# A change to a kernel

A Trainium2 kernel in Tile. Each change is traced through the code before it is run; then its result is given, and at the end why.

## The inputs

From the reference program:

~~~python
D_MODEL = 1024
BATCH = 1
SEQ = 1024
DEPTH = 1
GRID_W = 64
CTX_LEN = 256
N_DIR = 2
N_BRANCH = 2
EPS = 1e-6
LRU_WIDTH = 1024
LRU_HEADS = 16
LRU_HEAD_DIM = LRU_WIDTH // LRU_HEADS
LRU_CONV = 4
LRU_C = 8.0
SSD_INNER = 2 * D_MODEL
SSD_HEAD_DIM = 64
SSD_HEADS = SSD_INNER // SSD_HEAD_DIM
SSD_GROUPS = 4
SSD_STATE = 128
SSD_CONV = 4
SSD_CHUNK = 128
SSD_CONV_DIM = SSD_INNER + 2 * SSD_GROUPS * SSD_STATE
FFN_DIM = 2816
FFN_CONV = 3
IN_SIZES = (LRU_WIDTH, LRU_WIDTH, SSD_INNER, SSD_CONV_DIM, N_DIR * SSD_HEADS, N_BRANCH * D_MODEL)
IN_DIM = 2 * LRU_WIDTH + SSD_INNER + SSD_CONV_DIM + N_DIR * SSD_HEADS + N_BRANCH * D_MODEL
kernel_name = "hybrid_rglru_ssd_convffn_dit"
~~~

The reference program's inputs, by name, type and shape:

~~~text
x: float32 [1, 1024, 1024]
c: float32 [1, 1024]
ctx: float32 [1, 256, 1024]
c_ctx: float32 [1024]
ada_w: float32 [1, 1024, 6144]
ada_b: float32 [1, 6144]
norm_mix_w: float32 [1, 1024]
norm_ffn_w: float32 [1, 1024]
w_in: float32 [1, 1024, 9280]
lru_conv_w: float32 [1, 4, 1024]
lru_conv_b: float32 [1, 1024]
lru_wa: float32 [1, 2, 16, 64, 64]
lru_ba: float32 [1, 2, 1024]
lru_wx: float32 [1, 2, 16, 64, 64]
lru_bx: float32 [1, 2, 1024]
lru_lambda: float32 [1, 2, 1024]
lru_proj: float32 [1, 1024, 1024]
ssd_conv_w: float32 [1, 4, 3072]
ssd_conv_b: float32 [1, 3072]
ssd_dt_bias: float32 [1, 2, 32]
ssd_a_log: float32 [1, 2, 32]
ssd_d: float32 [1, 32]
ssd_norm_w: float32 [1, 2048]
ssd_proj: float32 [1, 2048, 1024]
w_out: float32 [1, 1024, 1024]
ffn_w_up: float32 [1, 1024, 5632]
ffn_conv_w: float32 [1, 3, 3, 2816]
ffn_conv_b: float32 [1, 2816]
ffn_w_down: float32 [1, 2816, 1024]
final_norm_w: float32 [1024]
~~~

## The kernel

This version passes the check below. Parts that the changes do not touch are left out, as marked.

~~~python
from contextlib import nullcontext
import numpy as np
import concourse.bass as bass
import concourse.tile as tile
from concourse import mybir
F32 = mybir.dt.float32
F32R = mybir.dt.float32r
AF = mybir.ActivationFunctionType
ALU = mybir.AluOpType
PSUM = bass.MemoryType.PSUM
DRAM = bass.MemoryType.DRAM
P = 128
D = 1024
T = 1024
TX = 256
KD = D // P
H = T // 2
NC = T // P
LRU_TILES = 8
XS_TILES = 16
GROUPS = 4
HEADS = 32
NF = 22
EPS = 1e-6
MIX_TILES = 72
M_LX, M_LG, M_Z, M_XS, M_B, M_C, M_GT = 0, 8, 16, 32, 48, 52, 56
VEC_LAYOUT = [
    ("norm_mix_w", 8), ("norm_ffn_w", 8), ("final_norm_w", 8), ("ada_b", 48),
    ("lru_conv_w", 32), ("lru_conv_b", 8), ("lru_ba", 16), ("lru_bx", 16), ("lru_lambda", 16),
    ("ssd_conv_w", 96), ("ssd_conv_b", 24), ("ssd_d", 16), ("ssd_norm_w", 16),
    ("ffn_conv_w", 198), ("ffn_conv_b", 22), ("cc", 16), ("dt_bias", 1), ("a_log", 1),
]
VOFF = {}
# ... lines 34 to 37 left out
NV = _n
class Builder:
    def __init__(self, nc, tc, A):
        self.nc, self.tc, self.A = nc, tc, A
        self.uid = 0
        self.wslot = 0
        self.groom = False
        self.turn = False
        self.wx = None
        self.pinned = False
        self.st = getattr(nc, self.STORE)
    STORE = "sync"
    def nm(self, s):
        self.uid += 1
        return f"{s}_{self.uid}"
    BUFS = {"L": 10, "adaw": 8, "raw": 2, "cacc": 4, "csg": 2, "row": 1, "xdg": 4}
    def t(self, pool, cols, tag, dt=F32, parts=P):
        shape = [parts] + (list(cols) if isinstance(cols, (list, tuple)) else [cols])
        kw = {"bufs": self.BUFS[tag]} if tag in self.BUFS else {}
        return pool.tile(shape, dt, tag=tag, name=self.nm(tag), **kw)
    def v(self, name, j=0, n=1, parts=P):
        o = VOFF[name] + j
        return self.vec[:parts, o : o + n]
    def dram(self, shape, tag):
        return self.dpool.tile(shape, F32, tag=tag, name=self.nm(tag))
    def wload(self, src, n=1024, kn=8):
        nc = self.nc
        with self.prio():
            raw = self.t(self.wp, n, "raw")
            nc.sync.dma_start(raw, src)
            self.wslot = (self.wslot + 1) % (3 if self.wx is not None else 2)
            pool = self.wx if self.wslot >= 2 else self.wp
            hi = self.t(pool, n, f"whi{self.wslot}", F32R)
            lo = self.t(pool, n, f"wlo{self.wslot}", F32R)
            self.split(raw, hi, lo)
        return hi.rearrange("p (k m) -> p k m", k=kn), lo.rearrange("p (k m) -> p k m", k=kn)
    HP = True
    def prio(self):
        return self.tc.high_priority() if self.HP else nullcontext()
    DRAIN = True
    LDRAIN = False
    def drain(self):
        return self.tc.high_priority() if self.DRAIN else nullcontext()
    def queue_weights(self, order, ahead):
        self.worder, self.wnext, self.wahead, self.wready = order, 0, ahead, {}
    def take(self, key):
        i = self.worder.index(key)
        while self.wnext < min(i + 1 + self.wahead, len(self.worder)):
            k = self.worder[self.wnext]
            self.wready[k] = self.wload(self.A["wdt"] if k[0] == "dt" else self.A["w1"][k[1]])
            self.wnext += 1
        return self.wready.pop(key)
    def dense(self, ps, w, xh, xl, spans, kn=8):
        for _ in self.gdense(ps, w, xh, xl, spans, kn):
            pass
    def gdense(self, ps, w, xh, xl, spans, kn=8, xo=0):
        nc = self.nc
        hi, lo = w
        for k in range(kn):
            for i, (a, b) in enumerate(((hi, xh), (hi, xl), (lo, xh))):
                for (s, e) in spans:
                    o = ps[s // H] if isinstance(ps, list) else ps[:, s:e]
                    nc.tensor.matmul(o, a[:, k, :], b[k][:, xo + s : xo + e],
                                     start=(k == 0 and i == 0), stop=(k == kn - 1 and i == 2))
            yield
    def halves(self):
        self.turn = not self.turn
        if self.turn:
            ps = self.t(self.psD, T, "d")
            return [ps[:, :H], ps[:, H:]]
        return [self.t(self.psS, H, "s") for _ in range(2)]
    @staticmethod
    def weave(main, side, ratio):
        acc = 0.0
        nm = ns = 0
        for _ in main:
            nm += 1
            acc += ratio
            while acc >= 1.0 and side is not None:
                acc -= 1.0
                if next(side, "end") == "end":
                    side = None
                else:
                    ns += 1
        if side is not None:
            for _ in side:
                ns += 1
        return nm, ns
    def stt(self, out, in0, s, in1, op0=ALU.mult, op1=ALU.add):
        self.pin(self.nc.vector.scalar_tensor_tensor(out, in0, s, in1, op0=op0, op1=op1))
    def tt(self, out, a, b, op=ALU.mult):
        return self.pin(self.nc.vector.tensor_tensor(out, a, b, op=op))
    def act(self, out, in_, f, **kw):
        return self.pin(self.nc.scalar.activation(out, in_, f, **kw))
    def split(self, x, hi, lo):
        self.act(hi, x, AF.Copy)
        self.tt(lo, x, hi.bitcast(F32), op=ALU.subtract)
    def conv1d(self, acc, ps, L, wname, bname, j, nt):
        w = [self.v(wname, tap * nt + j) for tap in range(4)]
        self.act(acc[:, :L], ps[:, :L], AF.Identity, bias=self.v(bname, j), scale=w[2])
        self.stt(acc[:, 1:L], ps[:, 0 : L - 1], w[1], acc[:, 1:L])
        self.stt(acc[:, 2:L], ps[:, 0 : L - 2], w[0], acc[:, 2:L])
        self.stt(acc[:, 0 : L - 1], ps[:, 1:L], w[3], acc[:, 0 : L - 1])
    def rsqrt(self, pool, ps, n, inv, tag):
        nc = self.nc
        v = self.t(pool, n, tag + "v")
        a = self.t(pool, n, tag + "a")
        r = self.t(pool, n, tag + "r")
        nc.vector.tensor_scalar(v, ps, inv, EPS, op0=ALU.mult, op1=ALU.add)
        self.act(a, v, AF.Sqrt)
        nc.vector.reciprocal(r, a)
        self.tt(a, r, r)
        self.tt(a, a, v)
        nc.vector.tensor_scalar(a, a, -0.5, 1.5, op0=ALU.mult, op1=ALU.add)
        self.tt(r, r, a)
        return r
    def token_rs(self, pool, parts, n, inv, tag, ps=None):
        nc = self.nc
        nch = n // P
        if ps is None:
            ps = self.t(self.psS, nch, "s")
        for c in range(nch):
            for i, q in enumerate(parts):
                nc.tensor.matmul(ps[:, c : c + 1], q[:, c * P : (c + 1) * P], self.ones[:, 0:1],
                                 start=(i == 0), stop=(i == len(parts) - 1))
        return self.rsqrt(pool, ps[:, :nch], nch, inv, tag)
    def spread(self, pool, r, out, tag):
        nc = self.nc
        for c in range(r.shape[1]):
            dg = self.t(pool, P, tag + "dg")
            nc.vector.tensor_scalar(dg, self.ident, r[:, c : c + 1], None, op0=ALU.mult)
            nc.tensor.matmul(out[:, c * P : (c + 1) * P], self.ones, dg, start=True, stop=True)
    def log1p01(self, e, d, s, q):
        nc = self.nc
        nc.vector.tensor_scalar_add(d, e, 2.0)
        nc.vector.reciprocal(s, d)
        self.tt(s, s, e)
        self.tt(d, s, s)
        nc.vector.tensor_scalar_mul(q, d, 2.0 / 15.0)
        for k in range(6, 0, -1):
            self.stt(q, q, 2.0 / (2 * k + 1), d, op0=ALU.add, op1=ALU.mult)
        self.stt(q, q, 2.0, s, op0=ALU.add, op1=ALU.mult)
        return q
    def dt_chain(self, get, x, L, chunk):
        nc = self.nc
        nch = L // chunk
        e = get("e")
        self.stt(e, x, -1.0, x, op0=ALU.mult, op1=ALU.min)
        self.act(e, e, AF.Exp)
        q = self.log1p01(e, get("d"), get("s"), get("q"))
        yield
        self.stt(x, x, 0.0, q, op0=ALU.max, op1=ALU.add)
        nc.vector.tensor_scalar(e, x, self.a_neg, None, op0=ALU.mult)
        yield
        cs = get("d")
# ... lines 193 to 196 left out
        nc.gpsimd.memset(rmv[64:128, :, chunk - 1 : chunk], 0.0)
        nc.vector.tensor_tensor_scan(cs[0:64, :], rm[0:64, :], e[0:64, :], 0.0, op0=ALU.mult, op1=ALU.add)
        nc.vector.tensor_tensor_scan(cs[64:128, ::-1], rm[64:128, ::-1], e[64:128, ::-1], 0.0,
                                     op0=ALU.mult, op1=ALU.add)
        yield
        end = self.t(self.cpool, nch, "dtend")
        csv = cs.rearrange("p (c q) -> p c q", q=chunk)
        nc.vector.tensor_copy(end[0:64, :], csv[0:64, :, chunk - 1])
# ... lines 205 to 207 left out
        for (p0, ev) in ((0, end[0:64, :]), (64, end[64:128, ::-1])):
            self.tt(wv[p0 : p0 + 64], ev.unsqueeze(2).to_broadcast([64, nch, chunk]), csv[p0 : p0 + 64], op=ALU.subtract)
        self.act(w, w, AF.Exp)
        self.tt(w, w, x)
        self.dt_out = (cs, w, end)
    def to_tokens(self, src, nch, dst, halves, scale=1.0):
        nc = self.nc
        ps = self.t(self.psS, [nch, P], "s")
        for c in range(nch):
            nc.tensor.transpose(ps[:, c, :], src[:, c * P : (c + 1) * P], self.ident)
        for d in range(2):
            for hf in range(halves):
                o = d * 64 + hf * 32
                self.act(dst[:, hf * nch : (hf + 1) * nch, :, 2 * d : 2 * d + 2],
                         ps[:, :, o : o + 32].rearrange("p c (j h) -> p c j h", h=2), AF.Copy, scale=scale)
    def setup(self, cpool):
        nc, A = self.nc, self.A
        self.cpool = cpool
        self.vec = self.t(cpool, NV, "vec")
        nc.sync.dma_start(self.vec, A["vec"])
        self.ident = self.t(cpool, P, "ident")
        self.ones = self.t(cpool, P, "ones")
        nc.gpsimd.memset(self.ones, 1.0)
        nc.gpsimd.affine_select(out=self.ident, in_=self.ones, pattern=[[1, P]], compare_op=ALU.is_equal,
                                fill=0.0, base=0, channel_multiplier=-1)
        self.mods = self.t(cpool, [48], "mods")
        self.sv = self.t(cpool, [16, 2], "sv")
        self.sc = self.t(cpool, [8, 2], "sc")
        self.sc2 = self.t(cpool, [8], "sc2")
        self.a_neg = self.t(cpool, 1, "aneg")
        self.act(self.a_neg, self.v("a_log"), AF.Exp)
        nc.vector.tensor_scalar_mul(self.a_neg, self.a_neg, -1.0)
    def lam_chain(self, cpool, pool):
        nc = self.nc
        lam = self.v("lru_lambda", n=16)
        e = self.t(pool, 16, "lame")
        m = self.t(pool, 16, "lamm")
        self.nls = self.t(cpool, 16, "nls")
        self.pls = self.t(cpool, 16, "pls")
        self.stt(e, lam, -1.0, lam, op0=ALU.mult, op1=ALU.min)
        self.act(e, e, AF.Exp)
        q = self.log1p01(e, *[self.t(pool, 16, "lam" + c) for c in "dsq"])
        nc.vector.tensor_scalar(m, lam, 0.0, -1.0, op0=ALU.min, op1=ALU.mult)
        self.tt(m, m, q, op=ALU.add)
        nc.vector.tensor_scalar_mul(self.nls, m, 4.0)
        nc.vector.tensor_scalar_mul(self.pls, m, -8.0)
    def ada_group(self, pool, q, w, scc):
        nc = self.nc
        ps = self.t(self.psS, 256, "s")
        for k in range(8):
            for g in range(4):
                nc.tensor.matmul(ps[32 * g : 32 * g + 32, :], scc[:, k, :], w[k][:, g * 256 : g * 256 + 256],
                                 start=(k == 0), stop=(k == 7))
        yield
        row = self.t(pool, 256, "row")
        self.act(row, ps, AF.Copy)
        pt = self.t(self.psS, [2, 4, 2], "s")
        pick = self.ident.rearrange("p (g c) -> p g c", c=32)[:, :, 0:2]
        for i in range(2):
            nc.tensor.matmul(pt[:, i], row[:, i * P : (i + 1) * P], pick, start=True, stop=True)
        o = VOFF["ada_b"]
        bias = self.vec[:, o : o + 16].rearrange("p (s b) -> p s b", s=2)[:, :, 4 * q : 4 * q + 4]
        sv = self.sv.rearrange("p (s b) x -> p s b x", s=2)[:, :, 4 * q : 4 * q + 4, :]
        for i in range(2):
            self.tt(sv[:, i], pt[:, i], bias[:, i].unsqueeze(2).to_broadcast([P, 4, 2]), op=ALU.add)
        self.stt(self.sc[:, 4 * q : 4 * q + 4, :], sv[:, 1], 1.0,
                 self.v("norm_mix_w", 4 * q, 4).unsqueeze(2).to_broadcast([P, 4, 2]), op0=ALU.add, op1=ALU.mult)
        yield
    def ada_rest(self, p1):
        nc, A = self.nc, self.A
        crow = self.t(p1, 1024, "crow")
        nc.sync.dma_start(crow, A["crows"][0].partition_broadcast(P))
        self.act(crow, crow, AF.Silu)
        for i in range(32):
            w = self.t(p1, 1024, "adar")
            nc.sync.dma_start(w, A["ada2"][i])
            nc.vector.tensor_tensor_reduce(w, w, crow, 1.0, 0.0, op0=ALU.mult, op1=ALU.add,
                                           accum_out=self.mods[:, 16 + i : 17 + i])
            yield
    def ada_rest_end(self):
        self.tt(self.mods[:, 16:48], self.mods[:, 16:48], self.v("ada_b", 16, 32), op=ALU.add)
        self.stt(self.sc2, self.mods[:, 32:40], 1.0, self.v("norm_ffn_w", n=8), op0=ALU.add, op1=ALU.mult)
    def modulate(self, t, src, rs, xh, xl, scale, shift):
        self.stt(t, src, scale, rs, op0=ALU.mult, op1=ALU.mult)
        self.act(xh, t, AF.Identity, bias=shift)
        self.stt(xl, t, shift, xh.bitcast(F32), op0=ALU.add, op1=ALU.subtract)
    def start(self, cpool, ch, cl):
        nc, tc, A = self.nc, self.tc, self.A
        with tc.tile_pool(name="st1", bufs=1) as p1, tc.tile_pool(name="st2", bufs=2) as p2:
            cx = self.t(p1, [8, TX], "cx")
            xk = [self.t(p1, T, f"xk{k}") for k in range(KD)]
            for k in range(KD):
                nc.sync.dma_start(xk[k], A["xT"][k])
            nc.sync.dma_start(cx, A["ctxT"])
            aw = [[self.t(self.pH, T, f"H{8 + k}") for k in range(8)], [self.t(p2, T, "adaw") for k in range(8)]]
            for k in range(8):
                nc.sync.dma_start(aw[0][k], A["ada1"][0, k])
            scc = self.t(p1, [8, 32], "scc")
            nc.gpsimd.memset(scc, 0.0)
            self.lam_chain(cpool, p1)
            self.act(scc[:, :, 0:2], self.v("cc", n=16).rearrange("p (k i) -> p k i", i=2), AF.Silu)
            self.warm = self.t(cpool, 1, "warm")
            self.act(self.warm, self.ones[:, 0:1], AF.Sqrt)
            def norm_context():
                sq = [self.t(self.pH, [4, TX], f"H{h}") for h in range(2)]
                for h in range(2):
                    self.act(sq[h], cx[:, 4 * h : 4 * h + 4, :], AF.Square)
                self.tt(sq[0], sq[0], sq[1], op=ALU.add)
                self.tt(sq[0][:, 0:2], sq[0][:, 0:2], sq[0][:, 2:4], op=ALU.add)
                cr = self.token_rs(p1, [sq[0][:, 0], sq[0][:, 1]], TX, 1.0 / D, "cr")
                pcr = self.t(self.psS, TX, "s")
                self.spread(p2, cr, pcr, "x")
                crs = self.t(p1, TX, "ssc")
                self.act(crs, pcr, AF.Copy)
                return crs
            def norm_latent():
                ssx = self.t(p1, T, "ssx")
                for k in range(KD):
                    s2 = ssx if k == 0 else self.t(p2, T, "modt")
                    self.act(s2, xk[k], AF.Square)
                    if k:
                        self.tt(ssx, ssx, s2, op=ALU.add)
                xr = self.token_rs(p1, [ssx], T, 1.0 / D, "xr")
                pxr = [self.t(self.psS, H, "s") for _ in range(2)]
                xrs = self.t(p1, T, "ssx")
                for i in range(2):
                    self.spread(p2, xr[:, 4 * i : 4 * i + 4], pxr[i], "x")
                    self.act(xrs[:, i * H : i * H + H], pxr[i], AF.Copy)
                return xrs
            xrs = norm_latent()
            crs = norm_context()
            self.xh, self.xl = [], []
            def mod(k):
                self.modulate(cx[:, k, :], cx[:, k, :], crs, ch[k], cl[k], self.sc[:, k, 1:2], self.sv[:, k, 1:2])
                self.xh.append(self.t(self.pH, T, f"H{2 * k}", F32R))
                self.xl.append(self.t(self.pH, T, f"H{2 * k + 1}", F32R))
                self.modulate(xk[k], xk[k], xrs, self.xh[k], self.xl[k], self.sc[:, k, 0:1], self.sv[:, k, 0:1])
            order = [("dt", -1), ("lx", M_LX), ("lg", M_LG)]
            self.wahead = 0
            ws = [self.take(key) for key in order[:2]]
            for k in range(8):
                nc.sync.dma_start(aw[1][k], A["ada1"][1, k])
            ws.append(self.take(order[2]))
            groups = [self.ada_group(p2, q, aw[q], scc) for q in range(2)]
            for _ in groups[0]:
                pass
            self.wahead = self.AHEAD[0]
            self.pre = [self.t(self.psS, TX, "s"), self.t(self.psS, TX, "s"),
                        self.t(self.psD, T, "d"), self.t(self.psD, T, "d")]
            X = [(0, TX)]
            gens = [self.gdense(self.pre[0], ws[0], ch, cl, X), self.gdense(self.pre[1], ws[1], ch, cl, X),
                    self.gdense(self.pre[2], ws[1], self.xh, self.xl, self.FULL),
                    self.gdense(self.pre[3], ws[2], self.xh, self.xl, self.FULL)]
            for k in range(KD):
                mod(k)
                if k in (1, 2):
                    next(groups[1])
                for g in gens:
                    next(g)
    def first(self, cpool):
        nc, tc, A = self.nc, self.tc, self.A
        self.s0_d = self.dram([XS_TILES, P, 2 * P], "s0d")
        self.a_d = self.dram([LRU_TILES, P, T], "ad")
        self.gate_d = self.dram([16, P, T], "gated")
        order = [("dt", -1)]
        cts = [M_B + i for i in range(4)] + [M_XS + i for i in range(16)]
        b = self.SHARE
        share = [cts[b[j] : b[j + 1]] for j in range(LRU_TILES)]
        for j in range(LRU_TILES):
            n = self.FIRST_CTX if j else 0
            cx = [("cx", m) for m in share[j]]
            order += [("lx", M_LX + j)] + cx[:n] + [("lg", M_LG + j)] + cx[n:]
        order += [("g", M_GT + i) for i in range(self.EARLY)]
        with tc.tile_pool(name="cx1", bufs=1) as p1:
            self.ch = [self.t(p1, TX, f"ch{k}", F32R) for k in range(KD)]
            self.cl = [self.t(p1, TX, f"cl{k}", F32R) for k in range(KD)]
            hp, self.HP = self.HP, False
            self.queue_weights(order, self.AHEAD[0])
            self.start(cpool, self.ch, self.cl)
            with tc.tile_pool(name="lr1", bufs=1) as q1, tc.tile_pool(name="lr2", bufs=2) as q2:
                self.q1, self.q2 = q1, q2
                self.wtok = self.t(q1, [2, 16, 4], "cwtok")
                self.bt = {}
                self.HP = hp
                tails = []
                back = None
                for j in range(LRU_TILES):
                    self.weave(self.lru_main(j, share[j], tails), back, self.RATIO[0])
                    back = self.chain(*([self.dt_context(q1)] if j == 0 else []), self.lru_back(j))
                self.weave(self.chain(*tails, *[self.gate(i) for i in range(self.EARLY)]), back, self.RATIO[6])
    AHEAD = (2, 1)
    SHARE = (0, 2, 5, 8, 11, 14, 17, 20, 20)
    EARLY = 1
    RATIO = (0.85, 2.5, 0.5, 3, 1, 1, 3)
    @staticmethod
    def chain(*gens):
        for g in gens:
            yield from g
    def dt_context(self, q1):
        x = self.t(q1, TX, "L")
        self.act(x, self.pre[0], AF.Identity, bias=self.v("dt_bias"))
        yield from self.dt_chain(lambda c: self.t(q1, TX, "L"), x, TX, TX)
        yield
        self.to_tokens(self.dt_out[1], 2, self.wtok, 1)
        yield
    def lru_main(self, j, share, tails):
        steps = self.lru_steps(j, share, tails)
        for i, _ in enumerate(steps):
            yield
            if i % self.EVERY == 0 and len(tails) > self.KEEP and next(tails[0], "end") == "end":
                tails.pop(0)
    FIRST_CTX = 1
    LAG = 3
    EVERY = 2
    KEEP = 2
    def lru_steps(self, j, share, tails):
        n = self.FIRST_CTX if j else 0
        for key in self.lru_front(j):
            yield
            if key == "lx":
                for m in share[:n]:
                    yield from self.context(m, tails)
        for m in share[n:]:
            yield from self.context(m, tails)
    def context(self, m, tails):
        while len(tails) > self.LAG:
            yield from tails.pop(0)
        yield from self.context_front(m, tails)
    def context_front(self, m, tails):
        w = self.take(("cx", m))
        ps = self.t(self.psS, TX, "s")
# ... lines 439 to 477 left out
    def lru_front(self, j):
        nc, A, p1, p2 = self.nc, self.A, self.q1, self.q2
        L = TX + T
# ... lines 481 to 503 left out
        self.tt(ul, u, uh.bitcast(F32), op=ALU.subtract)
# ... lines 505 to 513 left out
    def lru_back(self, j):
        nc, A, p1 = self.nc, self.A, self.q1
        u, uh, ul, gh, gl, ge = self.lru_state
        L = TX + T
        parts = [(0, TX), (TX, TX + H), (TX + H, L)]
# ... lines 519 to 559 left out
    FULL = [(0, H), (H, T)]
    def ssd(self):
        nc, tc, A = self.nc, self.tc, self.A
        F = self.FULL
# ... lines 564 to 567 left out
        with tc.tile_pool(name="sc1", bufs=1) as q1, tc.tile_pool(name="sg1", bufs=1) as g1, \
                tc.tile_pool(name="sp1", bufs=1) as p1, tc.tile_pool(name="sp2", bufs=2) as p2:
# ... lines 570 to 615 left out
        self.to_tokens(cs, 4, cst, 2, scale=-1.0)
# ... lines 617 to 622 left out
    def load_E(self, j, hf):
        E = self.t(self.p2, [2, 2, 4, P], "E")
        self.nc.sync.dma_start(E.rearrange("p h d c l -> p (h d c l)"),
                               self.tok[3][j, hf].rearrange("h d t -> (h d t)").partition_broadcast(P))
        self.E[j, hf] = E
    def load_R(self, j, hf):
        self.R = self.t(self.p1, [2, H], "R")
        for h in range(2):
            self.nc.sync.dma_start(self.R[h * 64 : h * 64 + 64].rearrange("p d t -> p (d t)"),
                                   self.tok[3][j, hf, h].rearrange("d t -> (d t)").partition_broadcast(64))
    LATE = 4
    LEAD = 2
    def gates_of(self, j):
        mid = 16 - self.EARLY - self.LATE
        if j == XS_TILES:
            return range(16 - self.LATE, 16)
        i = self.EARLY + j - (XS_TILES - mid)
        return range(i, i + 1) if i >= self.EARLY else range(0)
    def ssd_order(self):
        order = []
        for j in range(XS_TILES):
            if j % 4 == 0:
                order += [("B", M_B + j // 4), ("C", M_C + j // 4)]
            order += [("x", M_XS + j), ("z", M_Z + j)] + [("g", M_GT + i) for i in self.gates_of(j)]
        return order + [("g", M_GT + i) for i in self.gates_of(XS_TILES)]
    def ssd_front(self, j):
        g1, p1, p2, F = self.g1, self.p1, self.p2, self.FULL
# ... lines 650 to 668 left out
        ps = self.t(self.psD, T, "d")
# ... lines 670 to 684 left out
    def gate(self, i):
        w = self.take(("g", M_GT + i))
        ps = self.t(self.psD, T, "d")
        yield from self.gdense(ps, w, self.xh, self.xl, self.FULL)
        for hf in range(2):
            sg = self.t(self.gp, H, "sg")
            with self.drain():
                self.act(sg, ps[:, hf * H : hf * H + H], AF.Copy)
            self.st.dma_start(self.gate_d[i, :, hf * H : hf * H + H], sg)
        yield
    def group_prep(self, g):
        nc, g1 = self.nc, self.g1
        BT, CT = self.bc[g]
        btok = self.t(g1, [NC, P], "btok")
        GU = self.t(g1, [NC, P], "GU")
        GL = self.t(g1, [NC, P], "GL")
# ... lines 701 to 718 left out
    def group_end(self, g):
        nc, p1 = self.nc, self.p1
        ssq = self.grp[g][4]
        rs = self.token_rs(p1, [ssq], T, 1.0 / 512, "grs")
        yield
        pst = self.t(self.psS, P, "s")
        nc.tensor.transpose(pst[:NC, :], rs, self.ident)
        rst = self.t(p1, P, "rst", parts=NC)
        self.act(rst, pst[:NC, :], AF.Copy)
        self.st.dma_start(self.rs_d[g], rst)
        yield
# ... lines 730 to 742 left out
        for _ in range(self.LEAD):
# ... lines 744 to 747 left out
    def ssd_end(self):
        j = XS_TILES - 1
        yield from self.ssd_back(j)
        yield from self.ssd_y(j, 1)
        yield from self.group_end(GROUPS - 1)
    def ssd_tokens(self, j):
        nc, p1 = self.nc, self.p1
# ... lines 755 to 757 left out
        S = self.t(p1, [NC, 2, P], "S")
# ... lines 759 to 778 left out
        for s2 in range(0, 7, 2):
# ... lines 780 to 791 left out
    def ssd_decay(self, j, hf):
        dtt, cst = self.tok[:2]
        _, _, GU, GL, _ = self.grp[j // 4]
        c0 = hf * 4
        E = self.E.pop((j, hf))
        m = self.t(self.p2, [2, 4, P], "m0")
        self.yst[j]["m"][hf] = m
        parts = [(h, c) for h in range(2) for c in range(4)]
# ... lines 800 to 817 left out
    def ssd_y(self, j, hf):
        nc, p1, p2 = self.nc, self.p1, self.p2
        CT, _, _, _, ssq = self.grp[j // 4]
# ... lines 821 to 824 left out
        R = self.R
# ... lines 826 to 858 left out
    def both(a, b):
        live = [a, b]
        while live:
            for x in list(live):
                if next(x, "end") == "end":
                    live.remove(x)
                else:
                    yield
    def merge(self, pA, pM):
        nc, tc, A = self.nc, self.tc, self.A
        F = self.FULL
        with tc.tile_pool(name="mg1", bufs=1) as p1, tc.tile_pool(name="mg2", bufs=2) as p2:
# ... lines 871 to 922 left out
        return mh, ml
    def gate_room(self, pool):
        self.groom = not self.groom
        return self.t(self.gp, H, "sg") if self.groom else self.t(pool, H, "ga")
    def sumsq(self, pool, ssq, x, m):
        n = x.shape[-1]
        if m == 0:
            self.act(ssq, x, AF.Square)
        elif m < 7:
            sq = self.t(self.gp, H, "sg")[:, :n]
            self.act(sq, x, AF.Square)
            self.tt(ssq, ssq, sq, op=ALU.add)
        else:
            sq = self.t(pool, H, "sql")[:, :n]
            self.tt(sq, x, x)
            return sq
    def norm(self, parts, n, apply, wait):
        p1, p2 = self.p1, self.p2
        for _ in range(wait[0]):
            yield
        r = self.token_rs(p1, parts, n, 1.0 / D, "fr", self.t(self.psD, T, "d"))
        for _ in range(wait[1]):
            yield
        ps = self.t(self.psD, T, "d")[:, :n]
# ... lines 947 to 951 left out
    def wout(self, mh, ml, x1, hf, sums):
        s, e = hf * H, hf * H + H
        ssq = self.t(self.p2, H, "ssq")
        self.act(self.warm, self.ones[:, 0:1], AF.Sqrt)
        for m in range(8):
            w = self.wload(self.A["wout"][m])
            ps = self.t(self.psS, H, "s")
            yield from self.gdense(ps, w, mh, ml, [(0, H)], xo=s)
            o = x1[m][:, s:e]
            self.stt(o, ps, self.mods[:, 16 + m : 17 + m], o)
            last = self.sumsq(self.p1, ssq, o, m)
        sums[hf] = [ssq, last]
    ROUNDS = [(0, 7), (7, 14), (14, 22)]
    PRODUCTS = ("11", "12", "s2", "s1", "s3", "s4", "22")
    CLASSIC = 2
    AHEAD_SPLIT = 3
    def pin(self, ins):
        return self.tc.keep_in_program_order(ins) if self.pinned else ins
    def ptt(self, out, a, b, op):
        self.pin(self.nc.gpsimd.tensor_tensor(out, a, b, op=op))
# ... lines 972 to 993 left out
    def conv2d(self, f, ps, ready=None):
# ... lines 995 to 1009 left out
    def up_load(self, f, i, x):
        r = self.t(x["pA"], T, f"A{12 + 2 * (f % 2) + i}")
        self.pin(self.nc.sync.dma_start(r, self.A["wup"][f + NF * i]))
        x["raw"].setdefault(f, []).append(r)
    def up_sum(self, f, i, x):
        u, v = x["raw"][f]
        if i == 0:
            q = self.t(self.wp, T, "raw")
            a, b = x["sums"][f] = (q[:, :H], q[:, H:])
            self.ptt(a, v[:, :H], v[:, H:], ALU.add)
        else:
            a, b = x["sums"][f]
            self.ptt(b, a, u[:, :H], ALU.subtract)
# ... lines 1023 to 1025 left out
        src = {"11": u[:, :H], "12": u[:, H:], "22": v[:, H:], "s1": a, "s2": b, "s3": a, "s4": b}[p]
# ... lines 1027 to 1042 left out
        ps = st["z"] if p in ("s3", "22") else st["u"][:, :H] if p == "12" else st["u"][:, H:]
# ... lines 1044 to 1071 left out
    def apart(self, q, st, p):
        other = st.get("copy") if p == "12" else st.get("sum") if p in ("s2", "s1", "s4") else None
        if other is not None:
            self.tc.declare_no_dep(q.ins, other.ins, reason="bank")
    def after(self, q, other):
        self.tc.add_manual_dep(q.ins, other.ins.name, mybir.DependencyInfo(
            mybir.DependencyClass.Sync, mybir.DependencyReason.DATA), reason="bank")
    def up_post(self, f, x):
        st = x["st"][f]
        yield from self.conv2d(f, st["u"], st["sum"])
        acc = self.convacc
        self.act(acc, acc, AF.Gelu_apprx_tanh)
        yield
        for i, v in ((1, st["s4"]), (0, st["s2"])):
            self.tt(acc[:, i * H : i * H + H], acc[:, i * H : i * H + H], v)
        yield
        self.pin(self.st.dma_start(self.h_d[f], acc))
        del x["st"][f]
        yield
# ... lines 1091 to 1104 left out
        self.pinned = True
# ... lines 1106 to 1128 left out
        self.pinned = False
        x["side"] = side
    H_ROOM = (("A0", "A1"), ("A2", "A3"), ("H4", "H5"), ("H6", "H7"), ("A4", "A5"), ("A6", "A7"), ("A8", "A9"),
# ... lines 1132 to 1134 left out
    WD_ROOM = (("A10", "A11"), ("H12", "H13"), ("H14", "H15"), ("H0", "H1"), ("H2", "H3"), ("H8", "H9"),
               ("H10", "H11"), ("A12", "A13"))
    def room(self, x, tag, dt=F32R):
        return self.t(x["pA"] if tag[0] == "A" else self.pH, T, tag, dt)
    def hload(self, f, x, raw=None, pool=False):
        raw = self.t(self.p2, T, "facc") if raw is None else raw
        self.pin(self.nc.sync.dma_start(raw, self.h_d[f]))
        h, l = [self.room(x, q) for q in self.H_ROOM[f]]
        self.act(h, raw, AF.Copy)
        (self.ptt if pool else self.tt)(l, raw, h.bitcast(F32), ALU.subtract)
        x["h"][f] = (h, l)
    def down(self, r, x):
        a, b = self.ROUNDS[r]
        kn = b - a
        xh, xl = [x["h"][f][0] for f in range(a, b)], [x["h"][f][1] for f in range(a, b)]
# ... lines 1150 to 1163 left out
    PIECES = [(0, 512), (512, 768), (768, 1024)]
# ... lines 1165 to 1168 left out
        xh, xl = [x["h"][f][0] for f in range(a, b)], [x["h"][f][1] for f in range(a, b)]
# ... lines 1170 to 1188 left out
    WAIT = (5, 3)
    def tail(self, mh, ml, pA, pM, out):
        nc, tc = self.nc, self.tc
        with tc.tile_pool(name="t1", bufs=1) as self.p1, tc.tile_pool(name="t2", bufs=2) as self.p2:
# ... lines 1193 to 1204 left out
            def apply0(k, rs):
                t = self.t(self.p2, T, "facc")[:, :H]
                self.stt(t, x1[k][:, :H], self.sc2[:, k : k + 1], rs, op0=ALU.mult, op1=ALU.mult)
                shift = self.mods[:, 24 + k : 25 + k]
                xh, xl = first[k]
                self.act(xh, t, AF.Identity, bias=shift)
                if k < 4:
                    self.act(b11[k], t, AF.Identity, bias=shift)
                self.stt(xl, t, shift, xh.bitcast(F32), op0=ALU.add, op1=ALU.subtract)
            def apply1(k, rs):
                i = k % 4
                if k < 4:
                    both[i] = halves(self.t(self.pH, T, f"H{12 + i}"))
                q = both[i][k // 4]
                self.stt(q, x1[k][:, H:], self.sc2[:, k : k + 1], rs, op0=ALU.mult, op1=ALU.mult)
                shift = self.mods[:, 24 + k : 25 + k]
                h, l = room(f"H{i}" if k < 4 else f"H{8 + i}")
                self.act(h, q, AF.Identity, bias=shift)
                self.act(q, q, AF.Identity, bias=shift)
                self.tt(l, q, h.bitcast(F32), op=ALU.subtract)
                x["b"]["t12" if k < 4 else "s4"][i] = (h, l)
            def part(p, k, src, tag, tt=self.tt):
                q = room(tag)
                self.act(q[0], src, AF.Copy)
                tt(q[1], src, q[0].bitcast(F32), ALU.subtract)
                x["b"][p][k] = q
# ... lines 1231 to 1245 left out
            def blocks_late():
                for _ in range(2):
                    yield
                for k in range(4):
                    a = self.t(self.p1, H, "s4")
                    (bh, bl), (th, tl) = [[q.bitcast(F32) for q in x["b"][p][k]] for p in ("12", "s2")]
                    self.tt(a, bh, th, op=ALU.subtract)
                    self.tt(a, a, bl, op=ALU.add)
                    self.tt(a, a, tl, op=ALU.subtract)
                    yield
                    part("22", k, a, f"H{k}")
                    yield
            def final(i):
                s, e = self.PIECES[i]
                def apply(k, rs):
                    o = x1[k][:, s:e]
                    self.stt(o, o, self.v("final_norm_w", k), rs, op0=ALU.mult, op1=ALU.mult)
                    nc.sync.dma_start(out[k, :, s:e], o)
                return self.norm(sums[i], e - s, apply, self.WAIT if i < len(self.PIECES) - 1 else (0, 0))
            for m in range(8):
                nc.sync.dma_start(x1[m], self.A["xT"][m])
            C = self.CLASSIC
# ... lines 1268 to 1283 left out
    def build(self, out):
        nc, tc = self.nc, self.tc
        with tc.tile_pool(name="consts", bufs=1) as cpool, \
                tc.tile_pool(name="dr", bufs=1, space=DRAM) as dpool, \
                tc.tile_pool(name="pH", bufs=1) as pH, \
                tc.tile_pool(name="psD", bufs=2, space=PSUM) as self.psD, \
                tc.tile_pool(name="psS", bufs=4, space=PSUM) as self.psS, \
                tc.tile_pool(name="wp", bufs=1) as self.wp:
            self.dpool, self.pH = dpool, pH
            self.setup(cpool)
            with tc.tile_pool(name="gp", bufs=1) as self.gp:
                with tc.tile_pool(name="wx1", bufs=1) as self.wx:
# ... lines 1296 to 1298 left out
                with tc.tile_pool(name="pA", bufs=1) as pA, tc.tile_pool(name="pM", bufs=1) as pM:
                    mh, ml = self.merge(pA, pM)
                    self.tail(mh, ml, pA, pM, out)
def host_layout(i):
    f = lambda a: np.ascontiguousarray(a)
    cols = lambda a: np.asarray(a).reshape(-1, P).T
    def tiles(w, kn):
        k, n = w.shape
        return f(w.reshape(kn, P, n // P, P).transpose(2, 1, 0, 3).reshape(n // P, P, kn * P))
# ... lines 1308 to 1312 left out
    out["w1"] = tiles(np.concatenate([w_in[:, :7168], w_in[:, 7232:]], axis=1), 8)
    wd = w_in[:, 7168:7232]
    wd = np.concatenate([wd[:, :32], wd[:, :32], wd[:, 32:], wd[:, 32:]], axis=1)
    out["wdt"] = tiles(wd, 8)[0]
# ... lines 1317 to 1324 left out
    ada1 = ada[:, :2048].reshape(8, P, 2, 8, 128)
# ... lines 1326 to 1349 left out
def kernel(**inputs):
# ... lines 1351 to 1354 left out
    arrays, A = {}, {}
    for n, a in lay.items():
        arrays[f"in_{n}"] = a
        A[n] = nc.dram_tensor(f"in_{n}", a.shape, F32, kind="ExternalInput").ap()
    out = nc.dram_tensor("out_t", (KD, P, T), F32, kind="ExternalOutput").ap()
# ... lines 1360 to 1365 left out
~~~

## The check

Each version is built for the chip and then run in the instruction-level simulator with its race detector on. The run must end, and the outputs must be finite and agree with the reference within bounds. A version can fail by a data race, a semaphore race, a deadlock, NaN or inf, wrong values, a read of memory that it has not written, or a refusal by the build. The simulator fills memory that was never written with NaN and refuses most reads of bytes that still belong to an earlier tile. Tile gives a tile its slot at its first write; tiles of one tag take their slots in the order in which the code first writes them, while other ready work may be reordered; a deadlock over slots is found when the kernel is built.

## Change 1, to the kernel above

~~~diff
--- before.py
+++ after.py
@@ -60,11 +60,12 @@
         return self.vec[:parts, o : o + n]
     def dram(self, shape, tag):
         return self.dpool.tile(shape, F32, tag=tag, name=self.nm(tag))
-    def wload(self, src, n=1024, kn=8):
+    def wload(self, src, n=1024, kn=8, raw=None):
         nc = self.nc
         with self.prio():
-            raw = self.t(self.wp, n, "raw")
-            nc.sync.dma_start(raw, src)
+            if raw is None:
+                raw = self.t(self.wp, n, "raw")
+                nc.sync.dma_start(raw, src)
             self.wslot = (self.wslot + 1) % (3 if self.wx is not None else 2)
             pool = self.wx if self.wslot >= 2 else self.wp
             hi = self.t(pool, n, f"whi{self.wslot}", F32R)
@@ -97,8 +98,8 @@
             for i, (a, b) in enumerate(((hi, xh), (hi, xl), (lo, xh))):
                 for (s, e) in spans:
                     o = ps[s // H] if isinstance(ps, list) else ps[:, s:e]
-                    nc.tensor.matmul(o, a[:, k, :], b[k][:, xo + s : xo + e],
-                                     start=(k == 0 and i == 0), stop=(k == kn - 1 and i == 2))
+                    self.pin(nc.tensor.matmul(o, a[:, k, :], b[k][:, xo + s : xo + e],
+                                              start=(k == 0 and i == 0), stop=(k == kn - 1 and i == 2)))
             yield
     def halves(self):
         self.turn = not self.turn
@@ -143,30 +144,32 @@
         v = self.t(pool, n, tag + "v")
         a = self.t(pool, n, tag + "a")
         r = self.t(pool, n, tag + "r")
-        nc.vector.tensor_scalar(v, ps, inv, EPS, op0=ALU.mult, op1=ALU.add)
+        self.pin(nc.vector.tensor_scalar(v, ps, inv, EPS, op0=ALU.mult, op1=ALU.add))
         self.act(a, v, AF.Sqrt)
-        nc.vector.reciprocal(r, a)
+        self.pin(nc.vector.reciprocal(r, a))
         self.tt(a, r, r)
         self.tt(a, a, v)
-        nc.vector.tensor_scalar(a, a, -0.5, 1.5, op0=ALU.mult, op1=ALU.add)
+        self.pin(nc.vector.tensor_scalar(a, a, -0.5, 1.5, op0=ALU.mult, op1=ALU.add))
         self.tt(r, r, a)
         return r
     def token_rs(self, pool, parts, n, inv, tag, ps=None):
-        nc = self.nc
         nch = n // P
         if ps is None:
             ps = self.t(self.psS, nch, "s")
+        self.token_sums(ps, parts, nch)
+        return self.rsqrt(pool, ps[:, :nch], nch, inv, tag)
+    def token_sums(self, ps, parts, nch):
+        nc = self.nc
         for c in range(nch):
             for i, q in enumerate(parts):
-                nc.tensor.matmul(ps[:, c : c + 1], q[:, c * P : (c + 1) * P], self.ones[:, 0:1],
-                                 start=(i == 0), stop=(i == len(parts) - 1))
-        return self.rsqrt(pool, ps[:, :nch], nch, inv, tag)
+                self.pin(nc.tensor.matmul(ps[:, c : c + 1], q[:, c * P : (c + 1) * P], self.ones[:, 0:1],
+                                          start=(i == 0), stop=(i == len(parts) - 1)))
     def spread(self, pool, r, out, tag):
         nc = self.nc
         for c in range(r.shape[1]):
             dg = self.t(pool, P, tag + "dg")
-            nc.vector.tensor_scalar(dg, self.ident, r[:, c : c + 1], None, op0=ALU.mult)
-            nc.tensor.matmul(out[:, c * P : (c + 1) * P], self.ones, dg, start=True, stop=True)
+            self.pin(nc.vector.tensor_scalar(dg, self.ident, r[:, c : c + 1], None, op0=ALU.mult))
+            self.pin(nc.tensor.matmul(out[:, c * P : (c + 1) * P], self.ones, dg, start=True, stop=True))
     def log1p01(self, e, d, s, q):
         nc = self.nc
         nc.vector.tensor_scalar_add(d, e, 2.0)
@@ -235,8 +238,6 @@
         self.sc = self.t(cpool, [8, 2], "sc")
         self.sc2 = self.t(cpool, [8], "sc2")
         self.a_neg = self.t(cpool, 1, "aneg")
-        self.act(self.a_neg, self.v("a_log"), AF.Exp)
-        nc.vector.tensor_scalar_mul(self.a_neg, self.a_neg, -1.0)
     def lam_chain(self, cpool, pool):
         nc = self.nc
         lam = self.v("lru_lambda", n=16)
@@ -256,15 +257,15 @@
         ps = self.t(self.psS, 256, "s")
         for k in range(8):
             for g in range(4):
-                nc.tensor.matmul(ps[32 * g : 32 * g + 32, :], scc[:, k, :], w[k][:, g * 256 : g * 256 + 256],
-                                 start=(k == 0), stop=(k == 7))
+                self.pin(nc.tensor.matmul(ps[32 * g : 32 * g + 32, :], scc[:, k, :], w[k][:, g * 256 : g * 256 + 256],
+                                          start=(k == 0), stop=(k == 7)))
         yield
         row = self.t(pool, 256, "row")
         self.act(row, ps, AF.Copy)
         pt = self.t(self.psS, [2, 4, 2], "s")
         pick = self.ident.rearrange("p (g c) -> p g c", c=32)[:, :, 0:2]
         for i in range(2):
-            nc.tensor.matmul(pt[:, i], row[:, i * P : (i + 1) * P], pick, start=True, stop=True)
+            self.pin(nc.tensor.matmul(pt[:, i], row[:, i * P : (i + 1) * P], pick, start=True, stop=True))
         o = VOFF["ada_b"]
         bias = self.vec[:, o : o + 16].rearrange("p (s b) -> p s b", s=2)[:, :, 4 * q : 4 * q + 4]
         sv = self.sv.rearrange("p (s b) x -> p s b x", s=2)[:, :, 4 * q : 4 * q + 4, :]
@@ -302,68 +303,97 @@
             aw = [[self.t(self.pH, T, f"H{8 + k}") for k in range(8)], [self.t(p2, T, "adaw") for k in range(8)]]
             for k in range(8):
                 nc.sync.dma_start(aw[0][k], A["ada1"][0, k])
+            order = [("dt", -1), ("lx", M_LX), ("lg", M_LG)]
+            raws = []
+            for i, (key, m) in enumerate(order):
+                raws.append(self.t(self.wp, T, "raw") if i < 2 else self.t(self.pH, T, "H7"))
+                nc.sync.dma_start(raws[i], A["wdt"] if key == "dt" else A["w1"][m])
+            for k in range(8):
+                nc.sync.dma_start(aw[1][k], A["ada1"][1, k])
             scc = self.t(p1, [8, 32], "scc")
             nc.gpsimd.memset(scc, 0.0)
+            self.pinned = True
+            self.act(self.a_neg, self.v("a_log"), AF.Exp)
             self.lam_chain(cpool, p1)
+            self.pin(nc.vector.tensor_scalar_mul(self.a_neg, self.a_neg, -1.0))
             self.act(scc[:, :, 0:2], self.v("cc", n=16).rearrange("p (k i) -> p k i", i=2), AF.Silu)
             self.warm = self.t(cpool, 1, "warm")
+            px = self.t(self.psS, 8, "s")
+            pairs = []
+            for k in range(KD):
+                sq = self.t(self.pH, T, f"H{k}" if k < 6 else "H6") if k != 7 else self.t(p1, T, "sq7")
+                self.act(sq, xk[k], AF.Square)
+                pairs.append(sq)
+                if k % 2:
+                    self.tt(pairs[k - 1], pairs[k - 1], sq, op=ALU.add)
+            sq = [self.t(self.pH, [4, TX], f"H{1 + 2 * h}") for h in range(2)]
+            for h in range(2):
+                self.act(sq[h], cx[:, 4 * h : 4 * h + 4, :], AF.Square)
             self.act(self.warm, self.ones[:, 0:1], AF.Sqrt)
-            def norm_context():
-                sq = [self.t(self.pH, [4, TX], f"H{h}") for h in range(2)]
-                for h in range(2):
-                    self.act(sq[h], cx[:, 4 * h : 4 * h + 4, :], AF.Square)
-                self.tt(sq[0], sq[0], sq[1], op=ALU.add)
-                self.tt(sq[0][:, 0:2], sq[0][:, 0:2], sq[0][:, 2:4], op=ALU.add)
-                cr = self.token_rs(p1, [sq[0][:, 0], sq[0][:, 1]], TX, 1.0 / D, "cr")
-                pcr = self.t(self.psS, TX, "s")
-                self.spread(p2, cr, pcr, "x")
-                crs = self.t(p1, TX, "ssc")
-                self.act(crs, pcr, AF.Copy)
-                return crs
-            def norm_latent():
-                ssx = self.t(p1, T, "ssx")
-                for k in range(KD):
-                    s2 = ssx if k == 0 else self.t(p2, T, "modt")
-                    self.act(s2, xk[k], AF.Square)
-                    if k:
-                        self.tt(ssx, ssx, s2, op=ALU.add)
-                xr = self.token_rs(p1, [ssx], T, 1.0 / D, "xr")
-                pxr = [self.t(self.psS, H, "s") for _ in range(2)]
-                xrs = self.t(p1, T, "ssx")
-                for i in range(2):
-                    self.spread(p2, xr[:, 4 * i : 4 * i + 4], pxr[i], "x")
-                    self.act(xrs[:, i * H : i * H + H], pxr[i], AF.Copy)
-                return xrs
-            xrs = norm_latent()
-            crs = norm_context()
+            self.token_sums(px, pairs[::2], 8)
+            xr = self.rsqrt(p1, px, 8, 1.0 / D, "xr")
+            self.tt(sq[0], sq[0], sq[1], op=ALU.add)
+            pxr = self.t(self.psD, T, "d")
+            self.spread(p2, xr, pxr, "x")
+            self.tt(sq[0][:, 0:2], sq[0][:, 0:2], sq[0][:, 2:4], op=ALU.add)
+            pc = self.t(self.psS, 2, "s")
+            self.token_sums(pc, [sq[0][:, 0], sq[0][:, 1]], 2)
+            def scaled(k):
+                for (s, e) in self.FULL:
+                    self.tt(xk[k][:, s:e], xk[k][:, s:e], pxr[:, s:e])
+            scaled(0)
+            cr = self.rsqrt(p1, pc, 2, 1.0 / D, "cr")
+            pcr = self.t(self.psS, TX, "s")
+            self.spread(p2, cr, pcr, "x")
+            scaled(1)
+            for h in range(2):
+                c = cx[:, 4 * h : 4 * h + 4, :]
+                self.tt(c, c, pcr.unsqueeze(1).to_broadcast([P, 4, TX]))
+            groups = [self.ada_group(p2, q, aw[q], scc) for q in range(2)]
+            next(groups[0])
+            next(groups[0])
             self.xh, self.xl = [], []
-            def mod(k):
-                self.modulate(cx[:, k, :], cx[:, k, :], crs, ch[k], cl[k], self.sc[:, k, 1:2], self.sv[:, k, 1:2])
+            ws = [self.wload(None, raw=raws[0])]
+            def ctx(k):
+                self.pin(nc.vector.tensor_scalar(cx[:, k, :], cx[:, k, :], self.sc[:, k, 1:2], self.sv[:, k, 1:2],
+                                                 op0=ALU.mult, op1=ALU.add))
+                self.act(ch[k], cx[:, k, :], AF.Copy)
+            def latent(k):
                 self.xh.append(self.t(self.pH, T, f"H{2 * k}", F32R))
                 self.xl.append(self.t(self.pH, T, f"H{2 * k + 1}", F32R))
-                self.modulate(xk[k], xk[k], xrs, self.xh[k], self.xl[k], self.sc[:, k, 0:1], self.sv[:, k, 0:1])
-            order = [("dt", -1), ("lx", M_LX), ("lg", M_LG)]
-            self.wahead = 0
-            ws = [self.take(key) for key in order[:2]]
-            for k in range(8):
-                nc.sync.dma_start(aw[1][k], A["ada1"][1, k])
-            ws.append(self.take(order[2]))
-            groups = [self.ada_group(p2, q, aw[q], scc) for q in range(2)]
-            for _ in groups[0]:
-                pass
-            self.wahead = self.AHEAD[0]
-            self.pre = [self.t(self.psS, TX, "s"), self.t(self.psS, TX, "s"),
-                        self.t(self.psD, T, "d"), self.t(self.psD, T, "d")]
+                self.act(xk[k], xk[k], AF.Identity, bias=self.sv[:, k, 0:1], scale=self.sc[:, k, 0:1])
+                self.act(self.xh[k], xk[k], AF.Copy)
+            def low(k):
+                self.tt(cl[k], cx[:, k, :], ch[k].bitcast(F32), op=ALU.subtract)
+                self.tt(self.xl[k], xk[k], self.xh[k].bitcast(F32), op=ALU.subtract)
+            self.pre = [self.t(self.psS, TX, "s"), self.t(self.psS, TX, "s"), self.t(self.psD, T, "d"), None]
             X = [(0, TX)]
+            ctx(0)
+            latent(0)
+            ws.append(self.wload(None, raw=raws[1]))
             gens = [self.gdense(self.pre[0], ws[0], ch, cl, X), self.gdense(self.pre[1], ws[1], ch, cl, X),
-                    self.gdense(self.pre[2], ws[1], self.xh, self.xl, self.FULL),
-                    self.gdense(self.pre[3], ws[2], self.xh, self.xl, self.FULL)]
+                    self.gdense(self.pre[2], ws[1], self.xh, self.xl, self.FULL)]
             for k in range(KD):
-                mod(k)
-                if k in (1, 2):
-                    next(groups[1])
+                if k + 2 < KD:
+                    scaled(k + 2)
+                if k == 3:
+                    for _ in groups[1]:
+                        pass
+                if k + 1 < KD:
+                    ctx(k + 1)
+                    latent(k + 1)
+                low(k)
+                if k == 0:
+                    ws.append(self.wload(None, raw=raws[2]))
                 for g in gens:
                     next(g)
+                if k == 5:
+                    self.pre[3] = self.t(self.psD, T, "d")
+                    gens.append(self.gdense(self.pre[3], ws[2], self.xh, self.xl, self.FULL))
+                    for _ in range(6):
+                        next(gens[3])
+            self.pinned = False
+            self.wnext = 3
     def first(self, cpool):
         nc, tc, A = self.nc, self.tc, self.A
         self.s0_d = self.dram([XS_TILES, P, 2 * P], "s0d")
~~~

### Trace

1. The hunks, in order.
 - `wload` takes `raw=None`. A passed raw skips the tile and the DMA.
 - `gdense`, `rsqrt`, `spread` and `ada_group` matmuls and vector ops go through `self.pin`. `token_rs` is divided into `token_sums` plus `rsqrt`.
 - `setup` loses the two writes of `a_neg`. They move into `start`.
 - In `start`, three raws (tag `raw` twice, `H7` once) and `ada1[1]` are loaded early. Squares go to `H0` to `H6` and `sq7`, context squares to `H1` and `H3`. `ssx`, `modt` and `ssc` go away.
 - `pxr` becomes one `d` tile. `modulate` is replaced by `scaled`, `ctx`, `latent` and `low`. `pre[3]` is allocated at k == 5, and `wnext = 3` is set by hand.

2. Weight slots. `wload(None, raw=raws[0])` moves `wslot` 0→1 (`whi1`), raws[1] moves it 1→2 (`whi2`, in `wx`), and raws[2] moves it 2→0 (`whi0`). These are three separate tags, each first used here. Does the queue bookkeeping agree? `first` builds `order` as dt, lx0, `cx[:0]`, lg0 for j = 0, so indices 0, 1 and 2 are the three taken by hand. `self.wnext = 3` therefore points at the next key. `wahead` stays `AHEAD[0]`, as `queue_weights` set it, and `wready` is empty. This matches the state the old takes left.

3. Who writes the raws? `nc.sync.dma_start(raws[i], A["wdt"] if key == "dt" else A["w1"][m])` runs with m = M_LX and then M_LG. The `raw` tag has two buffers and receives two tiles. `H7` holds raws[2], which is read by the split at k = 0. The next `H7` tile is `xl[3]`, first written in `low(3)`. No square uses `H7`, because k = 6 picks `H6` and k = 7 picks `sq7`. The tag order is feasible.

4. The remaining H tags, with one buffer each.
 - `pairs[1]` in `H1` is last read by the add at k = 1, and `pairs[3]` in `H3` by the add at k = 3. Only then are the context squares written there.
 - `xh[0]` takes `H0` in `latent(0)`, after `token_sums(px, pairs[::2], 8)` has read pairs 0, 2, 4 and 6.
 - `xl[0]` takes `H1` in `low(0)`, after `token_sums(pc, ...)`.
 - `xl[1]` takes `H3` after the add of `sq[1]`.
 - `xh[4]` takes `H8` in `latent(4)` at k = 3. The matmuls of `groups[0]` read `aw[0]` long before.
 - `aw[1]` has eight `adaw` buffers and is read at k = 3.
 In every case the last reader precedes the next writer in code, so pinning cannot close a slot cycle here.

5. PSUM tag `s`, four slots. The first writes come in the order px, pc, pcr, g0.ps, g0.pt, pre[0], pre[1], g1.ps, g1.pt. When g0.pt is written, px has already been read by the `tensor_scalar` in `rsqrt`. pre[0] and pre[1] come after pc and pcr have been read (`cr = self.rsqrt(p1, pc, ...)` and the two context multiplies). At k = 3 two slots are held by pre[0] and pre[1], and two serve g1.ps and g1.pt. The peak fits.

6. PSUM tag `d`, two slots of two banks. `pxr` is written first and `pre[2]` at k = 0. Does `pre[3]` find a slot? `scaled(k + 2)` ends with `scaled(7)` at k = 5, before `self.pre[3] = self.t(self.psD, T, "d")` in the same trip. So the last reader of `pxr` precedes the first matmul into `pre[3]`, even with PE and VectorE both held to code order.

7. Trips of `gens[3]`. It is appended after `for g in gens` of trip 5 and advanced six times, k = 0 to 5, then once in trip 6 and once in trip 7. That makes eight, equal to `kn`, so `stop` is issued. The list `self.xh` is passed by reference and has seven entries at trip 5. `xl[5]` was written by `low(5)` earlier in that trip. The other three generators advance once per trip, eight times each.

8. Trip order of the operands. In trip 0, `scaled(2)`, `ctx(1)`, `latent(1)` and `low(0)` run, then the raws[2] split, then the matmuls at index 0. `ch[0]` and `xh[0]` come from before the loop. In trip 3, `for _ in groups[1]` finishes before `ctx(4)` and `latent(4)`, so `sc[:, 4]` and `sv[:, 4]` are written first. Indices 0 to 3 come from the two `next(groups[0])` calls, the second of which runs through the `stt` on `self.sc`. In trip 7 only `low(7)` and the matmuls run. Nothing is read before it is written.

9. Arithmetic. Old: x·scale·rs, plus shift, rounded into xh, with the remainder in xl. New: `scaled` multiplies by the broadcast rs, `latent` applies `scale=sc, bias=sv` in place, then copies to F32R, and `low` subtracts. Context does the same through `tensor_scalar` with mult and add. Columns are 0 for the latent and 1 for the context, as before. Could a square see a scaled xk? The `AF.Square` reads precede every `scaled`. The sum over eight squares is formed as four pairs and completed in PSUM, the same total.

10. Accumulation bits. `token_sums` finishes the accumulating matmuls of column c, four for px and two for pc, before column c + 1 starts. The Trainium skill's page PSUM — Partial Sum Buffer says a start clears the bits of the bank but not its data, so finished columns survive. Tile gives two TensorE instructions in one bank of one tile queue order, so PE does not interleave two columns, pinned or not. The four `ada_group` streams write partitions 32g to 32g+31, different quadrants, which that page calls independent.

11. Operand legality. `self.tt(c, c, pcr.unsqueeze(1).to_broadcast([P, 4, TX]))` has one PSUM input and one SBUF input. The same holds for `scaled`. The PSUM page allows at most one tensor input from PSUM on VectorE, so both are legal. Each spread matmul writes 128 columns and does not cross a bank: 4·128 = 512. `scaled` reads in halves, one bank each.

12. Moved `a_neg`. The tile is still allocated in `setup`. It is written in `start` by Exp and then multiplied by -1.0. The first printed read is in `dt_chain`, called from `dt_context` after `start` returns. Bytes, name and sign agree.

13. Pinning. `lam_chain` mixes pinned `tt`/`stt`/`act` with unpinned `nc.vector` ops inside `log1p01`. The unpinned ops depend only on earlier code, and the pinned ones wait on them, so the order as written is a valid schedule. `xdg` has four buffers for ten diagonals: the fifth `tensor_scalar` waits for matmul 1, which PE reaches without needing the fifth. No cycle forms.

14. Effect elsewhere. The second pinned region, in `ups`, is left out. If `gdense` or `norm` runs there, its matmuls are now held to code order. The activation and vector ops around them already were, so any such order follows the code. Whether anything there relied on early matmuls cannot be read.

15. Space. `st1` gains `sq7` (4 KiB) and loses `ssx` (4 KiB) and `ssc` (1 KiB). `st2` loses `modt` (8 KiB). The total falls.

16. Weighing. No step found a fault. The riskiest new access is the write of `pre[3]` into the slot of `pxr` under pinned order, and it is closed by `scaled(7)` being emitted earlier in trip 5. The reuse of `H7` is closed by the split at k = 0. The remaining doubt is the unprinted pinned region. The forecast is that the version passes.

Verdict before the run: it passes the check (chance of passing: 85 in 100).

### Result

The version passed the check. It also gave the right result on a Trainium2 chip.

## Why change 1 passed

A near version read memory that it had not written, or went out of bounds:

~~~text
RuntimeError: Attempt to read data for sbuf tensor sc_6_80 (id: 11) accessed memory that's uninitialized
~~~

From that version to this one:

~~~diff
--- before.py
+++ after.py
@@ -378,5 +378,6 @@
                     scaled(k + 2)
                 if k == 3:
-                    next(groups[1])
+                    for _ in groups[1]:
+                        pass
                 if k + 1 < KD:
                     ctx(k + 1)
~~~

The place that could most easily break is the second half of the modulation vectors. `ada_group` is a generator with two yields. Its first stretch issues only the matmuls into `ps`. Its second copies `row`, forms `pt`, and writes `sv` and `self.sc[:, 4 * q : 4 * q + 4, :]`. Group 1 therefore owns indices 4 to 7.

In the loop, `if k == 3:` stands before `ctx(k + 1)` and `latent(k + 1)`, which in that trip read `self.sc[:, 4, ...]` and `self.sv[:, 4, ...]`. The lines `for _ in groups[1]:` and `pass` run both stretches, so the four columns are written before the first read. Group 0 gets its two stretches from two `next(groups[0])` calls.

The near version had one `next(groups[1])` there. That issues the matmuls and stops at the first yield, and nothing printed resumes the generator, so indices 4 to 7 of `sc` and `sv` stay unwritten. The message names `sc_6_80` as uninitialized; `sc` is the sixth tile named in `setup`. The reader is likely the `tensor_scalar` of `ctx(4)`, since the message does not name the instruction. That a read needs an earlier write comes from the check's rule and the message; the order comes from the code.

The trace in hindsight. The forecast was right. Step 8 decided it: it saw that draining `groups[1]` in trip 3 precedes `ctx(4)` and `latent(4)`, and that two `next(groups[0])` calls cover indices 0 to 3. Step 16 put the greatest risk at `pre[3]` instead.

Step 14 is false in "The activation and vector ops around them already were". The diff newly pins three vector instructions in `rsqrt` and the `tensor_scalar` in `spread`, four statements in all.

Step 14 also rested on the left-out lines of the later pinned region and of `norm`. The pass settles that doubt for the build and the simulator, and the chip result adds that the outputs were right there too. Steps 5 and 6, on PSUM slots, are confirmed as far as a deadlock goes.

To carry over. When calls to a generator are regrouped, count its yields and check that the stretch that writes the result has run before its first reader, separately for each part of the tile.
